# Filler matmuls on TensorE at attention entry and after sum-of-squares reductions, written to a transpose bank

A Trainium2 kernel in raw Bass, reviewed for correctness before it was run.

## The reference

~~~python
import math
import jax, jax.numpy as jnp
from jax import lax
import numpy as np
D_MODEL = 1024
BATCH = 1
SEQ = 256
DEPTH = 4
GRID_W = 64
CTX_LEN = 256
N_MIXERS = 3
N_HEADS = 16
HEAD_DIM = D_MODEL // N_HEADS
WIN_H = 8
WIN_W = 16
CONV_W = 3
POOL_WINDOWS = (2, 4, 8, 16)
N_POOL_GROUPS = len(POOL_WINDOWS)
POOL_GC = D_MODEL // N_POOL_GROUPS
D_FF = ((8 * D_MODEL // 3 + 255) // 256) * 256
N_MOD = 6
EPS = 1e-6
N_LAYERS_A = (DEPTH + 2) // 3
N_LAYERS_B = (DEPTH + 1) // 3
N_LAYERS_C = DEPTH // 3
kernel_name = "hybrid_natten_shortconv_pool_dit"
def rms_norm(x, g):
    xf = x.astype(jnp.float32)
    y = xf * lax.rsqrt(jnp.mean(xf * xf, axis=-1, keepdims=True) + EPS)
    return (y * g.astype(jnp.float32)).astype(x.dtype)
def modulate(h, shift, scale):
    return h * (1 + scale) + shift
def swiglu(h, w1, w3, w2):
    return (jax.nn.silu(h @ w1) * (h @ w3)) @ w2
def neighbourhood_attention(hx, hc, w_qkv, w_o, rpb, need_ctx_out):
    B, N, D = hx.shape
    L = hc.shape[1]
    rows = N // GRID_W
    kh = min(WIN_H, rows)
    scale = HEAD_DIM ** -0.5
    qkv = (hx @ w_qkv).reshape(B, rows, GRID_W, 3, N_HEADS, HEAD_DIM)
    q = qkv[:, :, :, 0] * scale
    k = qkv[:, :, :, 1]
    v = qkv[:, :, :, 2]
    qkv_c = (hc @ w_qkv).reshape(B, L, 3, N_HEADS, HEAD_DIM)
    q_c = qkv_c[:, :, 0] * scale
    k_c = qkv_c[:, :, 1]
    v_c = qkv_c[:, :, 2]
    qc = np.arange(GRID_W)[:, None]
    kc = np.arange(GRID_W)[None, :]
    col_start = np.clip(qc - WIN_W // 2, 0, GRID_W - WIN_W)
    col_mask = (kc >= col_start) & (kc < col_start + WIN_W)
    dc_idx = np.clip(kc - qc, -(WIN_W - 1), WIN_W - 1) + (WIN_W - 1)
    rpb_cols = rpb.astype(jnp.float32)[:, :, dc_idx]
    def row_block(r):
        start = jnp.clip(r - kh // 2, 0, rows - kh)
        k_band = lax.dynamic_slice_in_dim(k, start, kh, axis=1)
        v_band = lax.dynamic_slice_in_dim(v, start, kh, axis=1)
        q_r = lax.dynamic_index_in_dim(q, r, axis=1, keepdims=False)
        dr_idx = start + jnp.arange(kh) - r + (WIN_H - 1)
        bias = jnp.take(rpb_cols, dr_idx, axis=1).transpose(0, 2, 1, 3)
        s_lat = jnp.einsum('bqhd,brkhd->bhqrk', q_r, k_band).astype(jnp.float32) + bias[None]
        s_lat = jnp.where(col_mask[None, None, :, None, :], s_lat, -jnp.inf)
        s_lat = s_lat.reshape(B, N_HEADS, GRID_W, kh * GRID_W)
        s_ctx = jnp.einsum('bqhd,blhd->bhql', q_r, k_c).astype(jnp.float32)
        p = jax.nn.softmax(jnp.concatenate([s_lat, s_ctx], axis=-1), axis=-1).astype(v.dtype)
        o = jnp.einsum('bhqk,bkhd->bqhd', p[..., :kh * GRID_W],
                       v_band.reshape(B, kh * GRID_W, N_HEADS, HEAD_DIM))
        o = o + jnp.einsum('bhql,blhd->bqhd', p[..., kh * GRID_W:], v_c)
        return o
    o = lax.map(row_block, jnp.arange(rows))
    yx = o.transpose(1, 0, 2, 3, 4).reshape(B, N, D) @ w_o
    yc = None
    if need_ctx_out:
        s = jnp.einsum('blhd,bmhd->bhlm', q_c, k_c).astype(jnp.float32)
        p = jax.nn.softmax(s, axis=-1).astype(v_c.dtype)
        yc = jnp.einsum('bhlm,bmhd->blhd', p, v_c).reshape(B, L, D) @ w_o
    return yx, yc
def dwconv3_centred(u, w):
    up = jnp.pad(u, ((0, 0), (1, 1), (0, 0)))
    return up[:, :-2] * w[0] + up[:, 1:-1] * w[1] + up[:, 2:] * w[2]
def short_conv_mixer(h, w_in, conv_w, w_out):
    gb, gc, val = jnp.split(h @ w_in, 3, axis=-1)
    return (gb * dwconv3_centred(gc * val, conv_w)) @ w_out
def multiscale_pool_mixer(h, w_grp, ch_scale):
    B, N, D = h.shape
    hf = h.astype(jnp.float32)
    cs = jnp.concatenate([jnp.zeros((B, 1, D), jnp.float32), jnp.cumsum(hf, axis=1)], axis=1)
    t = np.arange(N)
    outs = []
    for g, win in enumerate(POOL_WINDOWS):
        lo = np.maximum(t - win // 2, 0)
        hi = np.minimum(t + win // 2, N)
        cnt = (hi - lo).astype(np.float32)
        sl = slice(g * POOL_GC, (g + 1) * POOL_GC)
        mean = (cs[:, hi, sl] - cs[:, lo, sl]) / cnt[None, :, None]
        outs.append(mean - hf[..., sl])
    pooled = jnp.stack(outs, axis=2).astype(h.dtype)
    y = jnp.einsum('bngc,gcd->bngd', pooled, w_grp).reshape(B, N, D)
    return y * ch_scale
def setup_inputs(seed: int = 0) -> dict:
    key = jax.random.key(seed)
    ks = jax.random.split(key, 20)
    D, F = D_MODEL, D_FF
    f32 = jnp.float32
    def nrm(k, shape, s):
        return jax.random.normal(k, shape, f32) * s
    return {
        "x": nrm(ks[0], (BATCH, SEQ, D), 1.0),
        "c": nrm(ks[1], (BATCH, D), 1.0),
        "ctx": nrm(ks[2], (BATCH, CTX_LEN, D), 1.0),
        "c_ctx": nrm(ks[3], (D,), 1.0),
        "adaln_w": nrm(ks[4], (DEPTH, D, N_MOD * D), 0.5 * D ** -0.5),
        "adaln_b": nrm(ks[5], (DEPTH, N_MOD * D), 0.02),
        "norm_mix_g": 1.0 + nrm(ks[6], (DEPTH, D), 0.05),
        "norm_ffn_g": 1.0 + nrm(ks[7], (DEPTH, D), 0.05),
        "ffn_w1": nrm(ks[8], (DEPTH, D, F), D ** -0.5),
        "ffn_w3": nrm(ks[9], (DEPTH, D, F), D ** -0.5),
        "ffn_w2": nrm(ks[10], (DEPTH, F, D), F ** -0.5),
        "na_w_qkv": nrm(ks[11], (N_LAYERS_A, D, 3 * D), D ** -0.5),
        "na_w_o": nrm(ks[12], (N_LAYERS_A, D, D), D ** -0.5),
        "na_rpb": nrm(ks[13], (N_LAYERS_A, N_HEADS, 2 * WIN_H - 1, 2 * WIN_W - 1), 0.2),
        "sc_w_in": nrm(ks[14], (N_LAYERS_B, D, 3 * D), D ** -0.5),
        "sc_conv_w": nrm(ks[15], (N_LAYERS_B, CONV_W, D), CONV_W ** -0.5),
        "sc_w_out": nrm(ks[16], (N_LAYERS_B, D, D), D ** -0.5),
        "pool_w": nrm(ks[17], (N_LAYERS_C, N_POOL_GROUPS, POOL_GC, POOL_GC), POOL_GC ** -0.5),
        "pool_scale": 1.0 + nrm(ks[18], (N_LAYERS_C, D), 0.1),
        "final_g": 1.0 + nrm(ks[19], (D,), 0.05),
    }
def reference(x, c, ctx, c_ctx, adaln_w, adaln_b, norm_mix_g, norm_ffn_g, ffn_w1, ffn_w3, ffn_w2,
              na_w_qkv, na_w_o, na_rpb, sc_w_in, sc_conv_w, sc_w_out, pool_w, pool_scale, final_g):
    silu_c = jax.nn.silu(c)
    silu_cc = jax.nn.silu(c_ctx)
    for layer in range(DEPTH):
        kind = layer % N_MIXERS
        j = layer // N_MIXERS
        need_ctx_out = layer < DEPTH - 1
        mx = jnp.split((silu_c @ adaln_w[layer] + adaln_b[layer])[:, None, :], N_MOD, axis=-1)
        mc = jnp.split(silu_cc @ adaln_w[layer] + adaln_b[layer], N_MOD, axis=-1)
        hx = modulate(rms_norm(x, norm_mix_g[layer]), mx[0], mx[1])
        if kind == 0 or need_ctx_out:
            hc = modulate(rms_norm(ctx, norm_mix_g[layer]), mc[0], mc[1])
        if kind == 0:
            yx, yc = neighbourhood_attention(hx, hc, na_w_qkv[j], na_w_o[j], na_rpb[j], need_ctx_out)
        elif kind == 1:
            yx = short_conv_mixer(hx, sc_w_in[j], sc_conv_w[j], sc_w_out[j])
            yc = short_conv_mixer(hc, sc_w_in[j], sc_conv_w[j], sc_w_out[j]) if need_ctx_out else None
        else:
            yx = multiscale_pool_mixer(hx, pool_w[j], pool_scale[j])
            yc = multiscale_pool_mixer(hc, pool_w[j], pool_scale[j]) if need_ctx_out else None
        x = x + mx[2] * yx
        hx = modulate(rms_norm(x, norm_ffn_g[layer]), mx[3], mx[4])
        x = x + mx[5] * swiglu(hx, ffn_w1[layer], ffn_w3[layer], ffn_w2[layer])
        if need_ctx_out:
            ctx = ctx + mc[2] * yc
            hc = modulate(rms_norm(ctx, norm_ffn_g[layer]), mc[3], mc[4])
            ctx = ctx + mc[5] * swiglu(hc, ffn_w1[layer], ffn_w3[layer], ffn_w2[layer])
    return rms_norm(x, final_g)
_drawn_inputs = setup_inputs
def setup_inputs(seed=0):
    import zlib
    import numpy as np
    out = dict(_drawn_inputs(seed))
    spreads = {}
    factors = {'na_rpb': 8.0}
    for name, (base, spread) in spreads.items():
        noise = np.random.default_rng([zlib.crc32(name.encode()), seed]).standard_normal(out[name].shape)
        drawn = base * np.exp(spread * noise) if base else spread * noise
        out[name] = __import__('jax').numpy.asarray(drawn.astype(out[name].dtype))
    for name, factor in factors.items():
        out[name] = (out[name] * factor).astype(out[name].dtype)
    return out
~~~

## The kernel before

This version passed the check below.

Parts that the change does not touch are left out, as marked.

~~~python
from contextlib import ExitStack
from typing import NamedTuple
import numpy as np
import concourse.bass as bass
from concourse import mybir
F32 = mybir.dt.float32
F32R = mybir.dt.float32r
ALU = mybir.AluOpType
ACT = mybir.ActivationFunctionType
AXX = mybir.AxisListType.X
P = 128
EPS = 1e-6
GRID_W = 64
WIN_W = 16
CONV_W = 3
POOL_WINDOWS = (2, 4, 8, 16)
N_MOD = 6
BIG = 3.0e38
UC = 256
AC = 512
PAD = 8
class Phase(NamedTuple):
# ... lines 23 to 35 left out
def sections(ph):
    total = ph.units // 2
    cuts = sorted({0, min(ph.ada_iters, total), total - 1, total})
    for a, b in zip(cuts, cuts[1:]):
        yield a, b - a, a < ph.ada_iters, a == total - 1
def iterate(eng, first, count, body):
    if count == 1:
        body(first)
    else:
        with eng.Fori(first, first + count) as i:
            body(i)
def plan(kt, ff_tiles, depth, n_tok, n_lat):
# ... lines 48 to 59 left out
    for layer in range(depth):
# ... lines 61 to 64 left out
        if kind == 0:
            add("q", layer, wide, kt, tok, fresh=True, ada_iters=own, ada_group=4)
            add("k", layer, wide, kt, n_tok, ada_iters=own, ada_group=6)
            add("v", layer, wide, kt, n_tok, ada_iters=own, ada_group=8)
            add("wo", layer, wide, kt, tok, ada_iters=own, ada_group=10)
        elif kind == 1:
            add("conv", layer, 2 * wide, kt, tok, fresh=True)
            add("gateb", layer, wide, kt, tok, chunks=wide)
            add("scout", layer, wide, kt, tok)
# ... lines 74 to 78 left out
        per.append(nxt * (groups - sum(per)))
        add("up", layer, tiles[0], kt, tok, per[0], layer + 1, 0, tiles[0] // 2, fresh=True)
        add("down", layer, 2 * wide, tiles[0] // 2, tok, per[1], layer + 1, per[0])
        add("up", layer, tiles[1], kt, tok, per[2], layer + 1, per[0] + per[1], tiles[1] // 2,
# ... lines 83 to 85 left out
def build(nc, x, c, ctx, c_ctx, adaln_w, adaln_b, norm_mix_g, norm_ffn_g, ffn_w1, ffn_w3, ffn_w2,
          na_w_qkv, na_w_o, na_rpb, sc_w_in, sc_conv_w, sc_w_out, pool_w, pool_scale, final_g, out):
    _, SEQ, D = x.shape
    CTX = ctx.shape[1]
    DEPTH = adaln_w.shape[0]
    FF = ffn_w1.shape[2]
    HEADS, DR, DC = na_rpb.shape[1:]
    KT = D // P
    TOK = SEQ + CTX
    ROWS = SEQ // GRID_W
    HD = D // HEADS
    SCALE = float(HD) ** -0.5
    FT = FF // P
    NC = N_MOD * KT
    AG = AC // P
    assert (SEQ, CTX, HD, DEPTH, DR // 2 + 1) == (256, 256, 64, 4, 8) and ROWS <= 8 and FF % UC == 0
    phases = plan(KT, FT, DEPTH, TOK, SEQ)
    following = dict(zip(range(len(phases)), phases[1:]))
    HALF = phases[[p.name for p in phases].index("up")].units
# ... lines 105 to 130 left out
    PW = SEQ + 2 * PAD
# ... lines 132 to 135 left out
    PG = 2 * D // AC
# ... lines 137 to 140 left out
    TR = 3
# ... lines 142 to 154 left out
    ones = new("ones", [P])
    ident = new("ident", [P])
    flip = new("flip", [P])
    mask = new("mask", [GRID_W])
# ... lines 159 to 170 left out
    pair = [nc.alloc_psum_tensor(f"pair{p}", [P, 2, 512], F32) for p in range(2)]
    sbank = [pair[0][:, 0, :], pair[0][:, 1, :], pair[1][:, 0, :], pair[1][:, 1, :]]
    ptb = [nc.alloc_psum_tensor(f"ptb{p}", [P, 512], F32) for p in range(2)]
    adap = nc.alloc_psum_tensor("adap", [P, 512], F32)
    ssp = nc.alloc_psum_tensor("ssp", [P, 512], F32)
    obank = [adap, ssp]
    psP = [pair[p][:, :, :] for p in range(2)]
    V_B = 0
    V_GM = DEPTH * NC
    V_GF = V_GM + DEPTH * KT
    V_CW = V_GF + DEPTH * KT
    V_PS = V_CW + CONV_W * KT
    V_FG = V_PS + KT
    V_C = V_FG + KT
    V_END = V_C + 2 * KT
# ... lines 186 to 202 left out
    def sem(name):
        return nc.alloc_semaphore(name)
# ... lines 205 to 229 left out
    def norm_tokens(r):
        return SEQ if r >= 2 * DEPTH - 1 else TOK
    ATT = [layer for layer in range(DEPTH) if layer % 3 == 0]
    JOBS = {layer: (2 * SEQ // P if layer == DEPTH - 1 else 2 * TOK // P) for layer in ATT}
    JBASE = {layer: sum(KT * JOBS[m] for m in ATT if m < layer) for layer in ATT}
# ... lines 235 to 239 left out
    def finals(ph):
        return ph.name in ("wo", "scout", "pool") or (ph.name == "down" and ph.tile0 > 0)
    def norm_of(ph):
        return 2 * ph.layer + (2 if ph.name == "down" else 1)
    def pair_base(r):
# ... lines 245 to 247 left out
    def pools(r):
        return r % 2 == 0 and (r // 2) % 3 == 2 and r < 2 * DEPTH
    def cols(s):
        return slice(s * SEQ, (s + 1) * SEQ)
# ... lines 252 to 288 left out
    with nc.Block() as block:
        @block.sync
        def _(sp):
# ... lines 292 to 324 left out
                        dst = braw[r0:r0 + GRID_W, h % 2, rq // 2, :].rearrange("p (r c) -> p r c", r=ROWS)
                        sp.dma_start(dst, src).then_inc(bias_in[h % 2], 16)
            for k, ph in enumerate(phases):
                nxt = following.get(k)
                for first, count, ada, last in sections(ph):
                    def body(i):
                        for par in range(2):
                            if not last:
                                load(ph, i + 1, par)
                            elif nxt:
                                load(nxt, 0, par)
                            if ada:
                                load_ada(ph, i, par)
                    iterate(sp, first, count, body)
                if ph.name == "v":
                    biases(ph.layer)
            for t in range(SEQ // P):
                sp.wait_ge(fin_ev, 2 * (t + 1))
                sp.dma_start(out[0, t * P:(t + 1) * P, :], fout[:, t, :]).then_inc(stored, 16)
            sp.wait_ge(stored, 16 * (SEQ // P))
        @block.gpsimd
        def _(pool):
            links = [0]
            def link(ins):
                links[0] += 1
                ins.then_inc(pool_c, 1)
                pool.wait_ge(pool_c, links[0])
            link(nc.gpsimd.memset(ident[:, :], 0.0))
            nc.gpsimd.affine_select(out=ident[:, :], in_=ident[:, :], compare_op=ALU.not_equal, fill=1.0,
                                    base=0, pattern=[[-1, P]], channel_multiplier=1).then_inc(consts, 1)
            nc.gpsimd.memset(ones[:, :], 1.0).then_inc(consts, 1)
            nc.gpsimd.memset(epst[:, :], EPS).then_inc(consts, 1)
            pool.wait_ge(consts, 3)
            link(nc.gpsimd.memset(flip[:, :], 0.0))
            for p0 in range(0, P, GRID_W):
                m = flip[p0:p0 + GRID_W, :]
                ins = nc.gpsimd.affine_select(out=m, in_=m, compare_op=ALU.not_equal, fill=1.0,
                                              base=-(p0 + GRID_W - 1), pattern=[[1, P]], channel_multiplier=1)
                ins.then_inc(consts, 1)
                pool.wait_ge(consts, 4 + p0 // GRID_W)
            link(nc.gpsimd.memset(mask[:, :], 0.0))
            hw = WIN_W // 2
            for p0 in range(0, P, GRID_W):
                m = mask[p0:p0 + GRID_W, 0:GRID_W - WIN_W]
                link(nc.gpsimd.affine_select(out=m, in_=m, compare_op=ALU.is_ge, fill=-BIG,
                                             base=hw - (GRID_W - 1), pattern=[[1, GRID_W - WIN_W]],
                                             channel_multiplier=1))
                m = mask[p0:p0 + GRID_W, WIN_W:GRID_W]
                link(nc.gpsimd.affine_select(out=m, in_=m, compare_op=ALU.is_ge, fill=-BIG,
                                             base=GRID_W - 1 + hw - 1 - WIN_W,
                                             pattern=[[-1, GRID_W - WIN_W]], channel_multiplier=-1))
            for g, win in enumerate(POOL_WINDOWS):
                hw = win // 2
                for e in range(hw):
                    nc.gpsimd.memset(ratio[:, g, e:e + 1], win / (e + hw))
                for e in range(1, hw):
                    nc.gpsimd.memset(ratio[:, g, 2 * PAD - e:2 * PAD - e + 1], win / (e + hw))
            wide_mask = mask[:, :].unsqueeze(1).to_broadcast([P, 2 * ROWS, GRID_W])
            def widest_sums():
                r = [q for q in range(2 * DEPTH) if pools(q)][0]
                pool.wait_ge(hh_done, KT * (r + 1))
                pool.wait_ge(pads_ready, 1)
                window_sums(len(POOL_WINDOWS) - 1, nc.gpsimd, link).then_inc(sums_ready, 1)
            for a, layer in enumerate(ATT):
                J, B = JOBS[layer], JBASE[layer]
                def masks(j, start):
                    for par in range(2):
                        pool.wait_ge(bias_in[par], (j + (a * KT + 1)) * 16 * ROWS)
                        if not start:
                            pool.wait_ge(nm_done, j * J + (B - J + par * (J // 2) + 2))
                        elif a:
                            pool.wait_ge(nm_done, B)
                        nc.gpsimd.tensor_tensor(
                            biasm[:, par, :, :].rearrange("p q (r c) -> p (q r) c", c=GRID_W),
                            braw[:, par, :, :].rearrange("p q (r c) -> p (q r) c", c=GRID_W),
                            wide_mask, ALU.add).then_inc(bias_ready, 1)
                masks(0, True)
                with pool.Fori(1, KT) as j:
                    masks(j, False)
                if a == 0:
                    widest_sums()
        @block.tensor
        def _(pe):
            mm, tp = nc.tensor.matmul, nc.tensor.transpose
            def reduce_ada(ph, i):
                a = i * 2 + (ph.ada_unit0 + 1)
                pe.wait_ge(ada_ops, a * 8 + 8)
                for s in range(2):
                    for t in range(AG):
                        col = (i + ph.ada_group) * AG + (s * NC + t)
                        ins = mm(adap[:, bass.ds(col, 1)], acc[:, s, t * P:(t + 1) * P], ones[:, 0:1],
                                 start=True, stop=True)
                ins.then_inc(ada_reduced, 1)
            def source(ph, kt, par):
                n = slice(0, ph.tokens)
                if ph.name == "down":
                    t = par * ph.slabs + kt
                    return uhi[:, t, n], ulo[:, t, n]
                if ph.name == "scout":
                    return yhi[:, kt, n], ylo[:, kt, n]
                return hhi[:, kt, n], hlo[:, kt, n]
            def slab_wait(ph, i, par, kt):
                if ph.fresh and par == 0:
                    r = 2 * ph.layer + (1 if ph.name == "up" else 0)
                    pe.wait_ge(h_done, h_base(r) + kt + 1)
                elif ph.name == "scout" and par == 0 and kt % 2 == 0:
                    pe.wait_ge(u_done, ph.chunk0 - KT // 2 + kt // 2 + 1)
                elif ph.name == "down" and (par * ph.slabs + kt) % 2 == 0 or ph.name == "down" and kt == 0:
                    chunks = (HALF if ph.tile0 == 0 else FT - HALF) // 2
                    pe.wait_ge(u_done, ph.chunk0 - chunks + (par * ph.slabs + kt) // 2 + 1)
            def unit(ph, i, par, start, reduced=None):
                n = i * 2 + (ph.unit0 + par)
                if ph.name == "pool":
                    pe.wait_ge(u_done, ph.chunk0 + 2 * i + par + 1)
                pe.wait_ge(lo_done, n + 1)
                if not (isinstance(i, int) and n < 2):
                    pe.wait_ge(drained[par], i + ph.unit0 // 2)
                out = pair[par]
                if ph.name == "v":
                    for tt in range(ph.tokens // P):
                        t = slice(tt * P, (tt + 1) * P)
                        o = out[:, tt // 2, tt % 2 * UC:(tt % 2 + 1) * UC]
                        for kt in range(ph.slabs):
                            mm(o, hhi[:, kt, t], whi[:, par, kt, :], start=kt == 0, stop=False)
                            mm(o, hlo[:, kt, t], whi[:, par, kt, :], start=False, stop=False)
                            ins = mm(o, hhi[:, kt, t], wlo[:, par, kt, :], start=False,
                                     stop=kt == ph.slabs - 1)
                        if reduced and tt == 0:
                            reduce_ada(*reduced)
                    ins.then_inc(pe_done, 1)
                    return
                for kt in range(ph.slabs):
                    if start:
                        slab_wait(ph, i, par, kt)
                    k0 = 2 * (2 * i + par) if ph.name == "pool" else 0
                    a, b = source(ph, k0 + kt, par)
                    for m in range(2):
                        w = slice(m * P, (m + 1) * P)
                        o = out[:, m, 0:ph.tokens]
                        mm(o, whi[:, par, kt, w], a, start=kt == 0, stop=False)
                        mm(o, whi[:, par, kt, w], b, start=False, stop=False)
                        ins = mm(o, wlo[:, par, kt, w], a, start=False, stop=kt == ph.slabs - 1)
                    if reduced and kt == 1:
                        reduce_ada(*reduced)
                ins.then_inc(pe_done, 1)
            def sum_squares(r):
                n = norm_tokens(r)
                pe.wait_ge(acc_done, 7 * (r + 1))
                mm(ssp[:, 0:n], ones[:, :], acc2[:, 0, 0:n], start=True, stop=False)
                mm(ssp[:, 0:n], ones[:, :], acc2[:, 1, 0:n], start=False, stop=False)
                for m in range(2):
                    pe.wait_ge(sq_done, KT * r + KT - 1 + m)
                    ins = mm(ssp[:, 0:n], ones[:, :], sq[:, m, 0:n], start=False, stop=m == 1)
                ins.then_inc(ss_done, 1)
            def attention(layer):
                J, B = JOBS[layer], JBASE[layer]
                NJ = J * KT
                last_v = [p for p in phases if p.name == "v" and p.layer == layer][0]
                uses = (last_v.unit0 + last_v.units) // 2
                pe.wait_ge(drained[0], uses)
                pe.wait_ge(drained[1], uses)
                def scores(t):
                    p, qt = job(layer, t % J)
                    j, f = t // J, slice(HD * p, HD * (p + 1))
                    w = width(qt)
                    if t >= 4:
                        pe.wait_ge(p_done, B + t - 3)
                    mm(sbank[t % 4][:, TOK - w:TOK], qT[f, j, qt * P:(qt + 1) * P], kT[f, j, TOK - w:TOK],
                       start=True, stop=True).then_inc(s_done, 1)
                def turn(t):
                    _, qt = job(layer, t % J)
                    pe.wait_ge(p_done, B + t + 1)
                    if t >= 2:
                        pe.wait_ge(pt_done, B + t - 1)
                    for k in range(width(qt) // P):
                        ins = tp(ptb[t % 2][:, k * P:(k + 1) * P], prob[:, t % 4, k * P:(k + 1) * P],
                                 ident[:, :])
                    ins.then_inc(tr_done, 1)
                def values(t):
                    p, qt = job(layer, t % J)
                    j = t // J
                    n = width(qt) // P
                    pe.wait_ge(pt_done, B + t + 1)
                    if t >= 2:
                        pe.wait_ge(o_done, B + t - 1)
                    if j >= 1 and t % J < 2:
                        pe.wait_ge(ot_free, 2 * (KT * ATT.index(layer) + j) - 1 + t % J)
                    c0 = (2 * j + p) * HD
                    for k in range(n):
                        ins = mm(obank[t % 2][:, 0:HD], ptsb[:, t % 2, k * P:(k + 1) * P],
                                 vt[:, TOK // P - n + k, c0:c0 + HD], start=k == 0, stop=k == n - 1)
                    ins.then_inc(pv_done, 1)
                def turn_out(j):
                    pe.wait_ge(o_done, B + J * (j + 1))
                    n = J // 4
                    for half in range(2):
                        for k in range(n):
                            ins = mm(obank[half][:, k * P:(k + 1) * P], otok[:, half * n + k, :], flip[:, :],
                                     start=True, stop=True)
                        ins.then_inc(ot_done, 1)
                scores(0)
                scores(1)
                scores(2)
                for t in range(NJ + 1):
                    if t + 3 < NJ:
                        scores(t + 3)
                    if t < NJ:
                        turn(t)
                    if t % J == 1 and t > J:
                        turn_out(t // J - 1)
                    if t >= 1:
                        values(t - 1)
                turn_out(KT - 1)
            pe.wait_ge(consts, 5)
            pe.wait_ge(small_in, 16 * len(small_parts))
            for t in range(3):
                n = min(P, V_END - t * P)
                ins = tp(ptb[0][:, t * P:t * P + n], stage[0:n, t, :], ident[0:n, 0:n])
            ins.then_inc(vt_done, 1)
            def turn_x(kt):
                if kt >= 4:
                    pe.wait_ge(x_init, kt - 3)
                for tt in range(TOK // P):
                    ins = tp(sbank[kt % 4][:, tt * P:(tt + 1) * P], xtok[:, tt, kt * P:(kt + 1) * P],
                             ident[:, :])
                ins.then_inc(xtr_done, 1)
            def first_ada(g):
                pe.wait_ge(apro_in[g], 16)
                if g >= 2:
                    pe.wait_ge(arow_done, g - 1)
                for kt in range(KT):
                    ins = mm(ptb[g % 2][0:2, :], sc[:, kt, :], apro[g][:, kt, :], start=kt == 0,
                             stop=kt == KT - 1)
                ins.then_inc(apro_done, 1)
            def turn_ada(g):
                pe.wait_ge(arow_done, g + 1)
                for t in range(AG):
                    col = g * AG + t
                    ins = tp(adap[:, col:col + NC + 1:NC], arow[0:2, g % 2, t * P:(t + 1) * P], ident[0:2, 0:2])
                ins.then_inc(arow_out, 1)
            pe.wait_ge(x_in[0], 16)
            pe.wait_ge(x_in[1], 16)
            for kt in range(KT // 2):
                turn_x(kt)
            pe.wait_ge(silu_done, 1)
            first_ada(0)
            for kt in range(KT // 2, KT):
                turn_x(kt)
            first_ada(1)
            turn_ada(0)
            first_ada(2)
            turn_ada(1)
            sum_squares(0)
            first_ada(3)
            turn_ada(2)
            turn_ada(3)
            owed = None
            for ph in phases:
                if ph.name == "wo":
                    pe.wait_ge(ot_free, 2 * KT * (ATT.index(ph.layer) + 1))
                total = ph.units // 2
                cuts = sorted({0, 1, total, min(ph.ada_iters + 1, total)})
                for first, end in zip(cuts, cuts[1:]):
                    def body(i):
                        if first == 0:
                            reduced = owed
                        else:
                            reduced = (ph, i - 1) if first <= ph.ada_iters else None
                        unit(ph, i, 0, first == 0, reduced)
                        unit(ph, i, 1, first == 0)
                    iterate(pe, first, end - first, body)
                owed = (ph, total - 1) if ph.ada_iters == total else None
                if owed and ph.name in ("v", "wo"):
                    reduce_ada(*owed)
                    owed = None
                if ph.name == "v":
                    attention(ph.layer)
                if finals(ph):
                    sum_squares(norm_of(ph))
            for t in range(SEQ // P):
                for kt in range(KT):
                    if t == 0:
                        pe.wait_ge(t_done, KT * 2 * DEPTH + kt + 1)
                    ins = tp(sbank[2 * t + kt // 4][:, kt % 4 * P:(kt % 4 + 1) * P],
                             fin[:, kt, t * P:(t + 1) * P], ident[:, :])
                ins.then_inc(fin_tr, 1)
        @block.scalar
        def _(act):
            go = nc.scalar.activation
            def split_hi(ph, i, par):
                n = i * 2 + (ph.unit0 + par)
                act.wait_ge(raw_in[par], (i + (ph.unit0 // 2 + 1)) * 16)
                if not (isinstance(i, int) and n < 2):
                    act.wait_ge(pe_done, n - 1)
                go(whi[:, par, 0:ph.slabs, :], raw[:, par, 0:ph.slabs, :], ACT.Copy).then_inc(hi_done, 1)
            def square(r, i, m, n):
                if not (isinstance(i, int) and i == 0):
                    act.wait_ge(acc_done, i * 2 + (7 * r + m))
                elif r:
                    act.wait_ge(ss_done, r)
                go(sq[:, m, 0:n], xT[:, i * 2 + m, 0:n], ACT.Square).then_inc(sq_done, 1)
            def drain(ph, i, par):
                n = ph.tokens
                u = i * 2 + par
                nn = i * 2 + (ph.unit0 + par)
                src = pair[par][:, :, 0:n]
                if ph.name in ("q", "k"):
                    act.wait_ge(pe_done, nn + 1)
                    if ph.name == "k":
                        go(kT[:, bass.ds(u * 2, 2), 0:n], src, ACT.Copy).then_inc(drained[par], 1)
                        return
                    for m in range(2):
                        first = pair[par][:, m, GRID_W - 1:GRID_W]
                        turned = bass.AP(first.tensor, first.offset,
                                         [list(first.ap[0]), [GRID_W, n // GRID_W], [-1, GRID_W]])
                        ins = go(qT[:, u * 2 + m, 0:n].rearrange("p (r c) -> p r c", c=GRID_W), turned,
                                 ACT.Copy, scale=SCALE)
                    ins.then_inc(drained[par], 1)
                elif ph.name == "v":
                    act.wait_ge(pe_done, nn + 1)
                    go(vt[:, :, bass.ds(u * UC, UC)],
                       pair[par][:, :, :].rearrange("p a (b c) -> p (a b) c", c=UC), ACT.Copy)\
                        .then_inc(drained[par], 1)
                elif ph.name == "up" and par == 0:
                    act.wait_ge(pe_done, nn + 1)
                    act.wait_ge(drained[1], i + ph.unit0 // 2)
                    go(gs[:, :, 0:n], src, ACT.Silu).then_inc(drained[par], 1)
                elif ph.name == "conv" and par == 0:
                    act.wait_ge(pe_done, nn + 1)
                    act.wait_ge(drained[1], i + ph.unit0 // 2)
                    go(gs[:, :, 0:n], src, ACT.Copy).then_inc(drained[par], 1)
            def chunk_hi(dst, n, ready, count):
                act.wait_ge(ready, count)
                go(dst, tb[:, :, 0:n], ACT.Copy).then_inc(uhi_done, 1)
            def pool_hi(g):
                chunk_hi(hhi[:, 2 * g:2 * g + 2, :], TOK, tb_ready, g + 1)
            def root(r):
                n = norm_tokens(r)
                act.wait_ge(ss_done, r + 1)
                if r:
                    act.wait_ge(t_done, KT * r)
                go(rstd[:, 0:n], ssp[:, 0:n], ACT.Sqrt, bias=epst[:, 0:1], scale=1.0 / D).then_inc(sd_done, 1)
            def norm(r):
                n = norm_tokens(r)
                layer, mix = r // 2, r % 2 == 0
                if r == 2 * DEPTH:
                    return
                for kt in range(KT):
                    act.wait_ge(t_done, KT * r + kt + 1)
                    for s in range(n // SEQ):
                        bias = modv[:, layer % 2, s, (0 if mix else 3) * KT + kt:(0 if mix else 3) * KT + kt + 1]
                        if mix and layer % 3 == 2:
                            dst = hp[:, 2 * kt + s, PAD:PAD + SEQ]
                        else:
                            dst = hhi[:, kt, cols(s)]
                        ins = go(dst, tr[:, kt % TR, cols(s)], ACT.Identity, bias=bias)
                    ins.then_inc(hh_done, 1)
            def attention(layer):
                J, B = JOBS[layer], JBASE[layer]
                a = ATT.index(layer)
                def exps(j, idx, start):
                    _, qt = job(layer, idx)
                    w = width(qt)
                    t = j * J + (B + idx)
                    act.wait_ge(nm_done, t + 1)
                    if not (start and idx < 4):
                        act.wait_ge(tr_done, t - 3)
                    if not start:
                        act.wait_ge(o_done, t - J + 1)
                    go(prob[:, idx % 4, 0:w], sbank[idx % 4][:, TOK - w:TOK], ACT.Exp,
                       bias=nmx[:, idx:idx + 1], accum_out=rsum[:, idx:idx + 1]).then_inc(p_done, 1)
                def copy_turned(j, idx, start):
                    _, qt = job(layer, idx)
                    t = j * J + (B + idx)
                    act.wait_ge(tr_done, t + 1)
                    if not (start and idx < 2):
                        act.wait_ge(pv_done, t - 1)
                    go(ptsb[:, idx % 2, 0:width(qt)], ptb[idx % 2][:, 0:width(qt)], ACT.Copy)\
                        .then_inc(pt_done, 1)
                def out_hi(j):
                    n = J // 4 * P
                    for half in range(2):
                        act.wait_ge(ot_done, j * 2 + (2 * KT * a + half + 1))
                        go(hhi[:, j, half * n:(half + 1) * n], obank[half][:, 0:n], ACT.Copy)\
                            .then_inc(ot_hi, 1)
                def tile(j, start):
                    for idx in range(J):
                        exps(j, idx, start)
                        if idx:
                            copy_turned(j, idx - 1, start)
                        elif not start:
                            copy_turned(j - 1, J - 1, False)
                        if idx == 1 and not start:
                            out_hi(j - 1)
                tile(0, True)
                with act.Fori(1, KT) as j:
                    tile(j, False)
                copy_turned(KT - 1, J - 1, False)
                out_hi(KT - 1)
            for src, t, r0, n in small_parts:
                act.dma_start(stage[r0:r0 + n, t, :], src).then_inc(small_in, 16)
            act.wait_ge(vt_done, 1)
            go(vecs[:, 0:V_END], ptb[0][:, 0:V_END], ACT.Copy).then_inc(vecs_done, 1)
            act.wait_ge(vecs_done, 1)
            go(sc[:, :, :], vecs[:, V_C:V_END].rearrange("p (s k) -> p k s", s=2), ACT.Silu)\
                .then_inc(silu_done, 1)
            def copy_rows(g):
                act.wait_ge(apro_done, g + 1)
                if g >= 2:
                    act.wait_ge(arow_out, g - 1)
                go(arow[0:2, g % 2, :], ptb[g % 2][0:2, :], ACT.Copy).then_inc(arow_done, 1)
            for kt in range(KT):
                act.wait_ge(x_init, kt + 1)
                square(0, kt // 2, kt % 2, TOK)
                if kt == KT // 2:
                    copy_rows(0)
            copy_rows(1)
            split_hi(phases[0], 0, 0)
            copy_rows(2)
            split_hi(phases[0], 0, 1)
            root(0)
            copy_rows(3)
            norm(0)
            for k, ph in enumerate(phases):
                nxt = following.get(k)
                for first, count, ada, last in sections(ph):
                    def body(i):
                        for par in range(2):
# ... lines 753 to 765 left out
                            if finals(ph):
# ... lines 767 to 770 left out
                                else:
                                    continue
                                r = norm_of(ph)
                                act.wait_ge(xt_done, q + pair_base(r) + 1)
                                square(r, q, 0, ph.tokens)
                                act.wait_ge(drained[par], i + (ph.unit0 // 2 + 1))
                                square(r, q, 1, ph.tokens)
                    iterate(act, first, count, body)
                if ph.name == "v":
                    attention(ph.layer)
                if finals(ph):
                    r = norm_of(ph)
                    root(r)
                    norm(r)
# ... lines 785 to 792 left out
        def _(dve):
# ... lines 794 to 853 left out
            def scales(r):
                if r == 2 * DEPTH:
                    return
                layer, mix = r // 2, r % 2 == 0
# ... lines 858 to 867 left out
            def norm(r):
# ... lines 869 to 871 left out
                def tr_free(kt):
                    if kt >= TR and pools(r):
                        dve.wait_ge(hh_done, KT * r + kt - TR + 1)
                    elif kt >= TR and r < 2 * DEPTH:
                        dve.wait_ge(h_done, h_base(r) + kt - TR + 1)
                def scaled(kt):
                    tr_free(kt)
                    for s in range(streams):
                        a = vecs[:, V_FG + kt:V_FG + kt + 1] if r == 2 * DEPTH else moda[:, s, kt:kt + 1]
                        dst = fin[:, kt, :] if r == 2 * DEPTH else tr[:, kt % TR, cols(s)]
                        ins = stt(out=dst, in0=xT[:, kt, cols(s)], scalar=a, in1=rstd[:, cols(s)],
                                  op0=ALU.mult, op1=ALU.mult)
# ... lines 884 to 894 left out
                for kt in range(KT + 1):
                    if kt < KT:
                        scaled(kt)
                    if kt and r < 2 * DEPTH:
                        low(kt - 1)
            def pooled_tiles(ph, g):
# ... lines 901 to 918 left out
            def attention(layer):
                J, B = JOBS[layer], JBASE[layer]
# ... lines 921 to 957 left out
                def tile(j, start):
                    for idx in range(J):
# ... lines 960 to 964 left out
                        elif not start:
                            normalise(j - 1, J - 3 + idx, False)
                tile(0, True)
                with dve.Fori(1, KT) as j:
                    tile(j, False)
# ... lines 970 to 973 left out
            def drain(ph, i, par):
# ... lines 975 to 1009 left out
                elif ph.name in ("wo", "scout", "pool"):
                    dve.wait_ge(pe_done, nn + 1)
                    residual(ph, i, par, i * 2 + par, True)
                elif ph.name == "down":
                    dve.wait_ge(pe_done, nn + 1)
# ... lines 1015 to 1030 left out
            for k, ph in enumerate(phases):
                nxt = following.get(k)
                if finals(ph):
                    start_squares(norm_of(ph))
                if ph.name == "down" and ph.tile0 and ph.layer < DEPTH - 1:
                    dve.wait_ge(ada_reduced, ph.ada_unit0 // 2)
                    take_mod(ph.layer + 1, 0, N_MOD)
                for first, count, with_ada, last in sections(ph):
                    def body(i):
                        for par in range(2):
# ... lines 1041 to 1057 left out
                            if finals(ph):
                                if ph.name != "down":
                                    if not (last and par == 1):
                                        add_squares(norm_of(ph), i * 2 + par, ph.tokens)
                                elif par == 1 and not last:
                                    add_squares(norm_of(ph), i, ph.tokens)
                    iterate(dve, first, count, body)
                if ph.name == "v":
                    if ph.ada_iters:
# ... lines 1067 to 1072 left out
                if finals(ph):
                    r = norm_of(ph)
                    pooled = pools(r)
                    if pooled:
# ... lines 1077 to 1088 left out
_INS = ["x", "c", "ctx", "c_ctx", "adaln_w", "adaln_b", "norm_mix_g", "norm_ffn_g", "ffn_w1", "ffn_w3",
        "ffn_w2", "na_w_qkv", "na_w_o", "na_rpb", "sc_w_in", "sc_conv_w", "sc_w_out", "pool_w",
        "pool_scale", "final_g"]
def kernel(**inputs):
# ... lines 1093 to 1098 left out
    for name in _INS:
        a = _np.ascontiguousarray(inputs[name])
        arrays[f"in_{name}_dram"] = a
        args.append(nc.dram_tensor(f"in_{name}_dram", a.shape, _mybir.dt.from_np(a.dtype), kind="ExternalInput").ap())
    shape = inputs["x"].shape
    args.append(nc.dram_tensor("out_0_dram", shape, _mybir.dt.float32, kind="ExternalOutput").ap())
# ... lines 1105 to 1108 left out
~~~

## The change

TensorE stands idle while other engines drain the V projection, compute the first softmax rows, or finish an RMS norm, and its clock gate may fall back to half rate in those gaps. The change adds `keep_warm(count)`, which issues identity-by-identity matmuls whose product nobody reads. It is called with 6 before the `drained` waits of attention, with 8 after the first three score matmuls, and with 26 after every sum-of-squares reduction of the phase loop except the last. The results go to the first 128 columns of `ptb[1]`, a bank that holds no live data at those points.

~~~diff
--- before.py
+++ after.py
@@ -466,8 +466,11 @@
                         ins = mm(o, wlo[:, par, kt, w], a, start=False, stop=kt == ph.slabs - 1)
                     if reduced and kt == 1:
                         reduce_ada(*reduced)
                 ins.then_inc(pe_done, 1)
+            def keep_warm(count):
+                for _ in range(count):
+                    mm(ptb[1][:, 0:P], ident[:, :], ident[:, :], start=True, stop=True)
             def sum_squares(r):
                 n = norm_tokens(r)
                 pe.wait_ge(acc_done, 7 * (r + 1))
                 mm(ssp[:, 0:n], ones[:, :], acc2[:, 0, 0:n], start=True, stop=False)
@@ -480,8 +483,9 @@
                 J, B = JOBS[layer], JBASE[layer]
                 NJ = J * KT
                 last_v = [p for p in phases if p.name == "v" and p.layer == layer][0]
                 uses = (last_v.unit0 + last_v.units) // 2
+                keep_warm(6)
                 pe.wait_ge(drained[0], uses)
                 pe.wait_ge(drained[1], uses)
                 def scores(t):
                     p, qt = job(layer, t % J)
@@ -524,8 +528,9 @@
                         ins.then_inc(ot_done, 1)
                 scores(0)
                 scores(1)
                 scores(2)
+                keep_warm(8)
                 for t in range(NJ + 1):
                     if t + 3 < NJ:
                         scores(t + 3)
                     if t < NJ:
@@ -600,8 +605,10 @@
                 if ph.name == "v":
                     attention(ph.layer)
                 if finals(ph):
                     sum_squares(norm_of(ph))
+                    if norm_of(ph) < 2 * DEPTH:
+                        keep_warm(26)
             for t in range(SEQ // P):
                 for kt in range(KT):
                     if t == 0:
                         pe.wait_ge(t_done, KT * 2 * DEPTH + kt + 1)
~~~

## The check

The check is the build for the chip, then a run in the instruction-level simulator with its race detector on. The run must end, and the outputs must be finite and agree with the reference within bounds. The ways it can end:

A. it passes
B. a data race: two accesses to the same memory (SBUF, PSUM or DRAM) that nothing orders, a PSUM bank conflict among them
C. a semaphore race: a wait that different increments can meet, or an increment or clear that is not ordered with a wait and can change what the wait sees
D. deadlock or hang: instructions wait on each other for ever, whether the build finds the cycle, the simulator stops, or the run times out
E. NaN or inf turns up in an output or on the way
F. wrong values: finite, but they differ from the reference by more than the check allows
G. a read of memory that was never written or still holds another tile's data, or an access out of bounds
H. the build refuses the kernel: no space, an operand or instruction that the hardware rules do not allow, or a check of the builder such as low-precision accumulation
I. the chip stops the program with an error

## The review, before the run

The only new memory effects are PE reads of `ident` and PE writes to `ptb[1][:, 0:P]`. No semaphore is incremented or waited on by the new code. The question is whether `ptb[1]` is free at all three call sites.

**Users of `ptb[1]`.** PE writes it in `first_ada(g)` for odd g and in `turn(t)` for odd t. ACT reads it in `copy_rows(g)` and `copy_turned`. The `vecs` transposes use `ptb[0]` only. Some DVE code is not shown, but the consumers of `apro_done` and `tr_done` that hand the bank back, through `arow_done` and `pt_done`, are both on ACT.

**Call 1, layer 0, `keep_warm(6)`.** It stands before the `drained` waits, so those do not protect it. The last earlier reader is `copy_rows(3)`. PE has already run `turn_ada(3)`, whose `pe.wait_ge(arow_done, g + 1)` asks for 4, and `copy_rows` posts exactly four increments. The read is therefore ordered before the first phase.

**Call 1, layer 3.** The last reader is the final `copy_turned` of layer 0. There J = 8, NJ = 64, B = 0. The loop runs `for t in range(NJ + 1)`, so `values(63)` waits `pt_done` >= 64, which covers the odd job 63 in `ptb[1]`. Between the layers only filler matmuls touch the bank.

**Call 2, `keep_warm(8)` after `scores(2)`.** No `turn` of this layer has been issued, so no ACT read is pending. `turn(0)` then writes `ptb[0]`. `turn(1)` overwrites `ptb[1]` without a `pt_done` wait, since that begins at t >= 2, but its predecessor writers are on the same in-order PE queue. The PSUM page of the Trainium skill says matmuls start and complete in program order. ACT reads after `tr_done`, carried by the last transpose, which follows every filler. The same-engine write-after-write is no new demand: every accumulation chain already rewrites its bytes with no semaphore.

**Call 3, `keep_warm(26)`.** It follows `sum_squares` for wo, scout, pool and the second down. After wo in layer 0 the `pt_done` >= 64 wait has passed. In layer 3, J = 4, NJ = 32, B = 64, and `values(31)` waited for 96. `norm_of` of the last down is 8, so `norm_of(ph) < 2 * DEPTH` skips it.

**Bank conflict.** `pair` takes four banks, `ptb` two, `adap` and `ssp` one each: eight in all, each `[P, 512]` F32 filling 2 KiB. ACT reading `ssp` in `root`, or DVE and ACT reading `pair`, `sbank` or `adap`, is in other banks than the fillers.

**Accumulation bits.** Each filler has `start=True, stop=True`, so it clears bits only in `ptb[1]`. No group is open there. The `ssp` group is closed with `stop=m == 1` before call 3.

**Operands.** `ident` is complete: PE waits `consts` >= 5 at its start, and the identity is the first of those increments. It is still used for the final transposes, so it is not recycled. The shape is K = 128, M = 128, N = 128, within one bank. Identity by identity is finite.

**Deadlock.** The fillers wait for nothing and only delay PE. No count or wait changes, and about 210 extra matmuls do not threaten the run ending.

**Python.** `keep_warm` is defined before `attention` and outside any `Fori` body. `ptb`, `ident` and `DEPTH` are in scope, and `mm` is bound at the top of the block.

The least trusted place is `keep_warm(6)`, because it precedes the waits and depends on ordering acquired much earlier. Both cases close through `arow_done` >= 4 and `pt_done` >= 64. The remaining risk is a detector that objects to unsynchronised overwrites on PE, or an unseen DVE user of `ptb`.

A 93%, B 3%, C 0.5%, D 0.5%, E 0.5%, F 1%, G 0.5%, H 0.5%, I 0.5%.

Forecast: A

## The result

The version passed the check.

## An earlier try

An earlier version of this change failed with a data race:

~~~text
RaceCondition: Single-core race (core 0)
WRITE(hhi_50) without proper synchronization with prior op READ(hhi_50) which is PE instruction #1635, but this WRITE is only synchronized with PE instructions through #1609.
Prior Instruction I-3383 :  PE Matmult out=[dt.float32@ptb1_set:[[512, 128], [1, 512]]] in=[dt.float32r@hhi_50_set+512:[[4096, 128], [1, 512]], dt.float32r@hhi_50_set:[[4096, 128], [1, 128]]] start_tensor_calc=True stop_tensor_calc=True tile_size=(128, 128) tile_position=(0, 0) 
Current Instruction I-10057 : ACT Activation wait:S[t_done]>=9 out=[dt.float32r@hhi_50_set:[[4096, 128], [1, 256]]] in=[dt.float32@tr_79_set:[[1536, 128], [1, 256]], dt.float32@modv_94_set+24:[[192, 128], [1, 1]], 1, 0] func=ActivationFunctionType.Identity 
~~~

From that version to this one:

~~~diff
--- before.py
+++ after.py
@@ -463,19 +463,19 @@
                         o = out[:, m, 0:ph.tokens]
                         mm(o, whi[:, par, kt, w], a, start=kt == 0, stop=False)
                         mm(o, whi[:, par, kt, w], b, start=False, stop=False)
                         ins = mm(o, wlo[:, par, kt, w], a, start=False, stop=kt == ph.slabs - 1)
                     if reduced and kt == 1:
                         reduce_ada(*reduced)
                 ins.then_inc(pe_done, 1)
             def keep_warm(count):
                 for _ in range(count):
-                    mm(ptb[1][:, :], hhi[:, 0, 0:P], hhi[:, 1, :], start=True, stop=True)
+                    mm(ptb[1][:, 0:P], ident[:, :], ident[:, :], start=True, stop=True)
             def sum_squares(r):
                 n = norm_tokens(r)
                 pe.wait_ge(acc_done, 7 * (r + 1))
                 mm(ssp[:, 0:n], ones[:, :], acc2[:, 0, 0:n], start=True, stop=False)
                 mm(ssp[:, 0:n], ones[:, :], acc2[:, 1, 0:n], start=False, stop=False)
                 for m in range(2):
                     pe.wait_ge(sq_done, KT * r + KT - 1 + m)
                     ins = mm(ssp[:, 0:n], ones[:, :], sq[:, m, 0:n], start=False, stop=m == 1)
                 ins.then_inc(ss_done, 1)
~~~

## Which parts matter

Each of these was run through the same check:

- the change without its part at lines 484 to 484 (from `pe.wait_ge(drained[0], uses)`) of the kernel before: passed the check
- the change without its part at lines 528 to 528 (from `for t in range(NJ + 1):`) of the kernel before: passed the check

## Why

The fillers carry no `then_inc`, so no other engine learns that they have finished until it waits for a later PE increment, or for an engine that has. That is safe only if nothing they read is rewritten by another engine before such an increment, and if nothing they write is still wanted, or is read elsewhere before a later PE increment. The version that passed meets both conditions. The earlier try broke the first.

**The operand.** The earlier try read `hhi[:, 0, 0:P]` and `hhi[:, 1, :]`. After `sum_squares(r)`, ACT runs `root(r)`, which waits `ss_done`, and then `norm(r)`, which writes `hhi[:, kt, cols(s)]`. The report shows an ACT Identity write with `S[t_done]>=9`. From `act.wait_ge(t_done, KT * r + kt + 1)` with KT = 8, that is r = 1, kt = 0, the norm after layer 0's `wo`.

The write was ordered only through PE instruction #1609, and the read is #1635. The gap of 26 equals `keep_warm(26)`. This fits #1609 being the matmul that increments `ss_done` and #1635 the last filler, though the report does not name them so. PE's next waits, on `lo_done`, `drained[0]` and `h_done` in the next phase's first `unit`, hold PE back for other engines and do not hold ACT back for the fillers.

The fix reads `ident`. Its writers in the printed code are the `memset` and `affine_select` at the start of the GpSimd block, and PE waits `consts` >= 5 before its first transpose. With no later writer, a read without an increment of its own cannot race.

**The target bank.** Each filler overwrites `ptb[1][:, 0:P]`, so earlier ACT reads must be over.

- In layer 0, `turn_ada(3)` waits `arow_done` >= 4, which covers `copy_rows(3)`, the last setup read of `ptb[1]`.
- After layer 0's attention, `values(63)` has waited `pt_done` >= 64.
- After layer 3's attention, with B = 64 and NJ = 32, `values(31)` has waited `pt_done` >= 96.
- `keep_warm(8)` stands before the layer's first `turn`, so no copy of this layer is pending.

The next ACT read of `ptb[1]` comes after `turn(1)` rewrites the same bytes on PE and posts `tr_done`.

**Other banks and flags.** `root` reads `ssp` while the 26 fillers may be running, but they write another bank. Each filler has `start=True, stop=True` in a bank with no open group, so no partial sum loses its bits.

**Slips that would break it (not run).** Aiming the fillers after `sum_squares` at `ssp` would overwrite what `root` reads after `ss_done`. Moving `keep_warm(8)` to just after `turn(1)` would overwrite transposed probabilities that ACT may not yet have copied.

**Runs with a part left out.** Each passed, one without `keep_warm(6)` and one without `keep_warm(8)`. They show that neither call is needed for the pass and that no order hangs on them. Leaving out `keep_warm(26)` was not run.

**Not settled.** The earlier try stopped at its first report, so whether it held a second fault is not shown. Some DVE lines are left out; the pass argues against a conflicting access there, but the printed code cannot prove it.

## On a chip

The pass does not show that 6, 8 or 26 fillers keep the clock up or shorten the run. The Trainium skill, page "TensorE: Matmul & The Clock Gate", says the gate follows a free-running window of about 3.4 µs and that its phase varies from run to run, so the counts would have to be measured on a chip.

## The review in hindsight

The forecast was right. The deciding step was to check `ptb[1]` at each call site with numbers: "`values(63)` waits `pt_done` >= 64" and "`values(31)` waited for 96". The count of about 210 extra matmuls also holds: 7 × 26 + 2 × 6 + 2 × 8.

One real weakness lies in the operand step: "It is still used for the final transposes, so it is not recycled." A later use does not by itself rule out a rewrite in between. The sound ground is that the printed writers of `ident` are the `memset` and `affine_select` at the start of the GpSimd block.

The review noted that no semaphore is incremented, but did not conclude that nothing releases the fillers' reads before the next PE increment. It named `keep_warm(6)` as the least trusted place. The earlier try was caught at `norm(1)`, where the 26-instruction gap points to the call after `sum_squares`, and it failed on what the fillers read, not on the bank they write.

## What to carry to other kernels

When instructions without a semaphore increment are added for timing alone, check their reads as strictly as their writes: no other engine knows that they have ended until it waits, itself or through an engine that has waited, for a later increment from the same engine, so a buffer that another engine rewrites without such a wait races with them. Take operands that are written once before the first use and never again. For the scratch target, find the last access to its bank by another engine and the wait that this engine has already passed for it, and the next such access and the increment it waits for, at every call site.
